# A change to a kernel

A Trainium2 kernel in raw Bass for eight cores. Each change is traced through the code before it is run; then its result is given, and at the end why.

## The inputs

From the reference program:

~~~python
D_MODEL = 2048
BATCH = 4
SEQ = 4096
DEPTH = 1
N_BRANCH = 2
BRANCH_WIDTH = 2048
GMLP_WIDTH = BRANCH_WIDTH
GMLP_GROUPS = 8
GMLP_GROUP_DIM = GMLP_WIDTH // GMLP_GROUPS
GMLP_CHUNK = 128
SSD_WIDTH = BRANCH_WIDTH
SSD_HEAD_DIM = 64
SSD_HEADS = SSD_WIDTH // SSD_HEAD_DIM
SSD_GROUPS = 8
SSD_HEADS_PER_GROUP = SSD_HEADS // SSD_GROUPS
SSD_STATE = 128
SSD_CONV = 4
SSD_CHUNK = 128
SSD_CONV_DIM = SSD_WIDTH + 2 * SSD_GROUPS * SSD_STATE
SSD_NORM_GROUP = SSD_WIDTH // SSD_GROUPS
IN_PROJ_DIM = 3 * GMLP_WIDTH + SSD_WIDTH + SSD_CONV_DIM + SSD_HEADS + N_BRANCH * D_MODEL
EPS = 1e-5
kernel_name = "hybrid_gmlp_ssd_gated_merge"
def setup_inputs(seed: int = 0) -> dict:
    key = jax.random.key(seed)
    ks = jax.random.split(key, 17)
    nrm = jax.random.normal
    x = nrm(ks[0], (BATCH, SEQ, D_MODEL), jnp.float32)
    norm_w = 1.0 + 0.02 * nrm(ks[1], (DEPTH, D_MODEL), jnp.float32)
    w_in = nrm(ks[2], (DEPTH, D_MODEL, IN_PROJ_DIM), jnp.float32) * D_MODEL ** -0.5
    b_gate = 0.02 * nrm(ks[3], (DEPTH, N_BRANCH, D_MODEL), jnp.float32)
    ln_v_w = 1.0 + 0.02 * nrm(ks[4], (DEPTH, GMLP_WIDTH), jnp.float32)
    ln_v_b = 0.02 * nrm(ks[5], (DEPTH, GMLP_WIDTH), jnp.float32)
    w_spatial = nrm(ks[6], (DEPTH, GMLP_GROUPS, GMLP_CHUNK, GMLP_CHUNK), jnp.float32) * GMLP_CHUNK ** -0.5
    b_spatial = 1.0 + 0.1 * nrm(ks[7], (DEPTH, GMLP_GROUPS, GMLP_CHUNK), jnp.float32)
    conv_w = jax.random.uniform(ks[8], (DEPTH, SSD_CONV, SSD_CONV_DIM), jnp.float32, -1.0, 1.0) * SSD_CONV ** -0.5
    conv_b = 0.02 * nrm(ks[9], (DEPTH, SSD_CONV_DIM), jnp.float32)
    dt0 = jnp.exp(jax.random.uniform(ks[10], (DEPTH, SSD_HEADS), jnp.float32, np.log(1e-3), np.log(1e-1)))
    dt_bias = dt0 + jnp.log(-jnp.expm1(-dt0))
    a_log = jnp.log(jax.random.uniform(ks[11], (DEPTH, SSD_HEADS), jnp.float32, 1.0, 16.0))
    d_skip = 1.0 + 0.1 * nrm(ks[12], (DEPTH, SSD_HEADS), jnp.float32)
    ssm_norm_w = 1.0 + 0.02 * nrm(ks[13], (DEPTH, SSD_WIDTH), jnp.float32)
    w_branch = nrm(ks[14], (DEPTH, N_BRANCH, BRANCH_WIDTH, D_MODEL), jnp.float32) * BRANCH_WIDTH ** -0.5
    w_out = nrm(ks[15], (DEPTH, D_MODEL, D_MODEL), jnp.float32) * D_MODEL ** -0.5
    final_norm_w = 1.0 + 0.02 * nrm(ks[16], (D_MODEL,), jnp.float32)
    return {"x": x, "norm_w": norm_w, "w_in": w_in, "b_gate": b_gate, "ln_v_w": ln_v_w, "ln_v_b": ln_v_b,
            "w_spatial": w_spatial, "b_spatial": b_spatial, "conv_w": conv_w, "conv_b": conv_b,
            "dt_bias": dt_bias, "a_log": a_log, "d_skip": d_skip, "ssm_norm_w": ssm_norm_w,
            "w_branch": w_branch, "w_out": w_out, "final_norm_w": final_norm_w}
~~~

## The kernel

This version passes the check below. Parts that the changes do not touch are left out, as marked.

~~~python
import numpy as np
from contextlib import ExitStack
import concourse.bass as bass
import concourse.mybir as mybir
from concourse.bass_utils import run_bass_kernel_spmd
F32 = mybir.dt.float32
BF16 = mybir.dt.bfloat16
AF = mybir.ActivationFunctionType
ALU = mybir.AluOpType
D = 2048
E = 2048
O1, O2, O3, O4 = 2048, 4096, 6144, 8192
OB = O4 + 2048
OC = OB + 1024
O5 = O4 + 4096
O6 = O5 + 32
EPS = 1e-5
NSLOT = 8
NXT = 3
NRS = 8
NCV = 3
NCA = 4
C_NW, C_LNW, C_LNB, C_CW, C_CB, C_SNW, C_BG, C_FW, C_DS, C_FLAG = 0, 16, 32, 48, 176, 208, 224, 256, 272, 288
NCOL = 289
NBLK = 176
# ... lines 26 to 43 left out
def is_main(p):
    return p >= 4
def pass_start(p):
    return 24.0 * p if p < 4 else 97.0 + 176.0 * (p - 4)
class Plan:
    def __init__(self):
        self.items = []
    def put(self, beat, *unit):
        self.items.append((beat, len(self.items), unit))
    def order(self):
        return [u for _, _, u in sorted(self.items)]
def conv_block(pl, t, p, n, i, silu):
    pl.put(t, "pj", p, n, i)
    pl.put(t + 1.05, "ev", p, n, i)
    pl.put(t + 1.3, "tp", p, n, i)
    pl.put(silu, "si", p, n, i)
# ... lines 60 to 80 left out
def plan_norm(pl, p, t_sq, step_sq, t_sc, step_sc):
    for k in range(16):
        pl.put(t_sq + k * step_sq, "sq", p, k)
        if p > 4:
            pl.put(t_sq + 0.6 + k * step_sq, "na", "x", p, k)
        if p <= 4 or k == 15:
            pl.put(t_sq + 1.2 + k * step_sq, "nx", p, k)
        pl.put(t_sc + k * step_sc, "sc", p, k)
    pl.put(t_sq + 1.3 + 15 * step_sq, "rs", p)
def plan_main(pl, p):
# ... lines 91 to 99 left out
    for cb in range(16):
# ... lines 101 to 108 left out
    for g in range(8):
# ... lines 110 to 126 left out
        pl.put(t + 7.4, "hb", p, g, 0)
        pl.put(t + 8.8, "hb", p, g, 1)
        pl.put(t + 9.0, "hb", p, g, 2)
        pl.put(t + 10.4, "hb", p, g, 3)
        pl.put(t + 7.9, "cb", p, g)
        pl.put(t + 8.2, "cm", p, g)
        for hl in range(4):
            pl.put(t + 9.2 + 0.5 * hl, "sg", p, g, hl)
            pl.put(t + 9.5 + 0.5 * hl, "re", p, g, hl)
        for j in range(2):
            pl.put(t + 11.2 + 0.01 * j, "eb", p, g, j)
        pl.put(t + 12.0, "ex", p, g)
        pl.put(t + 13.2, "yf", p, g)
        pl.put(t + 13.4, "yt", p, g)
        pl.put(t + 13.5, "sm", p, g)
        pl.put(t + 16.2, "yd", p, g)
        pl.put(t + 16.4, "yu", p, g)
        pl.put(t + 18.3, "ys", p, g)
# ... lines 145 to 167 left out
        pl.put(b - 2.7, "db", p)
        pl.put(b - 2.6, "dw", p)
        pl.put(b - 1.3, "dx", p)
        pl.put(b - 1.2, "de", p)
        pl.put(b + 0.9, "ac", p)
        pl.put(b + 1.0, "at", p)
    else:
        pl.put(b + 0.6, "da", p)
        pl.put(b + 0.8, "dt", p)
        pl.put(b + 2.6, "db", p)
        pl.put(b + 2.8, "dw", p)
        pl.put(b + 4.2, "dx", p)
        pl.put(b + 5.9, "de", p)
        pl.put(b + 0.2, "fh")
        pl.put(b + 5.0, "fH")
        pl.put(b + 4.6, "ac", p)
        pl.put(b + 4.7, "at", p)
def make_schedule():
    pl = Plan()
    plan_norm(pl, 0, -20.0, 0.5, -9.0, 0.5)
    pl.put(0.1, "su")
    pl.put(8.6, "k0", 0)
    pl.put(8.7, "k0", 1)
    pl.put(10.0, "kc")
    for p in range(4):
        plan_prefix(pl, p)
    for p in range(4, 8):
        plan_main(pl, p)
    for beat, _, u in sorted(pl.items):
        if u[0] == "sc" and u[1] < 4:
            pl.put(beat + 0.3, "xl", u[1] + 1, u[2])
        if u[0] == "sq" and u[1] > 4:
            pl.put(pass_start(u[1] - 1) + 98.2 + 2 * u[2], "xs", u[1], u[2])
        if u[0] == "ev" and u[2] == "o":
            b, d = pass_start(u[1]), u[3]
            pl.put(b + 130.0 + 4 * d if d < NRS else b + 161.5 + d - NRS, "xr", u[1], d)
    return pl.order(), {u: beat for beat, _, u in pl.items}
SCHED, BEAT = make_schedule()
CONVS = [u[1:] for u in SCHED if u[0] == "ev" and u[2] in ("x", "B", "C")]
CONV_AT = {v: i for i, v in enumerate(CONVS)}
WEIGHTS = []
# ... lines 209 to 213 left out
W_AT = {w: i for i, w in enumerate(WEIGHTS)}
def weight_given_back(w):
    p, name, i = w
    if name == "v":
        return ("vv", p, i // 4, 3)
    return ("pj", p, name, i)
def bank_given_back(u):
# ... lines 221 to 230 left out
    if k == "tr":
        return ("xd" if is_main(a[0]) else "xe",) + a
    if k == "st":
        return ("Hn", a[0], a[1], 2 * a[2] + 1 if is_main(a[0]) else 0)
    if k in ("nx", "nf", "da"):
        return ({"nx": "rq", "nf": "fq", "da": "d5"}[k], a[0])
    return ({"ch": "hoc", "vv": "bn", "mx": "mk", "k0": "rsw", "ac": "at1", "cb": "cm", "sg": "re", "eb": "E2",
             "yf": "yt", "yd": "yu", "yn": "ye"}[k],) + a
def released_by(u):
    k, a = u[0], u[1:]
    if k == "eb":
        return ("ex",) + a[:2]
    if k == "st":
        return ("hc", a[0], a[1], 2 * a[2] + 1 if is_main(a[0]) else 0)
    return ({"pj": "ev", "vv": "v1", "mx": "mk", "cb": "cm", "sg": "re", "yn": "ye", "ac": "at", "tr": "tv", "ch": "cx"}.get(k, k),) + a
LATE = {"tr": 0.9, "st": 0.7, "sg": 0.3, "vv": 0.4, "mx": 0.4}
def given_back_beat(u):
    return BEAT[released_by(u)] + LATE.get(u[0], 0.0)
def bank_plan():
    held, at, free = {}, {}, {}
    for u in SCHED:
        k = u[0]
        if k in ("pj", "ch", "vv", "mx", "k0", "ac", "cb", "sg", "eb", "yn", "tr", "st"):
            banks = [min((0, 1, 2, 3, 4, 7), key=lambda b: given_back_beat(held[b]) if b in held else -100.0)]
        elif k in ("yf", "yd"):
            banks = [5, 6]
        elif k == "nf" or k == "nx" and u[2] == (0 if u[1] <= 4 else 15):
            banks = [5]
        elif k == "da":
            banks = [6]
        else:
            continue
        at[u], free[u] = banks[0], []
        for b in banks:
            if b in held and bank_given_back(held[b]) not in free[u]:
                free[u].append(bank_given_back(held[b]))
            held[b] = u
    return at, free
BANK, BANK_FREE = bank_plan()
class Signals:
    def __init__(self, nc, es, known):
        self.nc, self.es, self.known = nc, es, known
        self.sems, self.value, self.count = {}, {}, {}
    def sem(self, kind):
        if kind not in self.sems:
            self.sems[kind] = self.es.enter_context(self.nc.semaphore("s_" + kind))
        return self.sems[kind]
    def on(self, kind, *key, by=1):
        n = self.value.get(kind, 0) + by
        self.value[kind] = n
        self.count[(kind,) + key] = n
        return self.sem(kind), by
    def at(self, kind, *key):
        return self.sem(kind), (self.known[(kind,) + key] if self.known else 1)
def build_program():
    known = {}
    for _ in range(2):
        nc, known = _build(known)
    return nc
def _build(known):
    nc = bass.Bass("TRN2", target_bir_lowering=False)
    x_all = nc.dram_tensor("x_all", [8, 128, 8192], F32, kind="ExternalInput").ap()
    wn = nc.dram_tensor("wn", [NBLK, 128, 2048], F32, kind="ExternalInput").ap()
    wdt_d = nc.dram_tensor("wdt", [128, 512], F32, kind="ExternalInput").ap()
    cols_d = nc.dram_tensor("cols", [128, NCOL], F32, kind="ExternalInput").ap()
    rows_d = nc.dram_tensor("rows", [128, 64], F32, kind="ExternalInput").ap()
    bsb_d = nc.dram_tensor("bsb", [128, 1024], F32, kind="ExternalInput").ap()
    wst_d = nc.dram_tensor("wst", [128, 1024], F32, kind="ExternalInput").ap()
    out_d = nc.dram_tensor("out", [4, 128, 8192], F32, kind="ExternalOutput").ap()
    with ExitStack() as es:
        sg = Signals(nc, es, known)
        on, at = sg.on, sg.at
        def sb(name, shape, dt):
            return es.enter_context(nc.sbuf_tensor("sb_" + name, shape, dt))
# ... lines 305 to 308 left out
        mg = vm[:].rearrange("p (k t) -> p k t", k=16)
# ... lines 310 to 313 left out
        cols = sb("cols", [128, NCOL], F32)
        rows = sb("rows", [128, 64], F32)
        ident = sb("ident", [128, 128], BF16)
        tri = sb("tri", [128, 128], BF16)
        ones = sb("ones", [128, 128], BF16)
        mask = sb("mask", [128, 128], F32)
        pick = sb("pick", [128, 32], BF16)
        pick64 = sb("pick64", [128, 32, 64], BF16)
        WgT = sb("WgT", [128, 8, 128], BF16)
        Kc = sb("Kc", [128, 16, 128], F32)
        hlast = sb("hlast", [128, 16, 4], BF16)
        wdt = sb("wdt", [128, 16, 32], BF16)
        negA = sb("negA", [128, 32], F32)
        H = sb("H", [128, 8, 256], F32)
# ... lines 328 to 340 left out
        scT = sb("scT", [128, 4, 512], BF16)
        dec = sb("dec", [128, 4, 512], F32)
        gat = dec[:].rearrange("p (a h) t -> p a h t", h=2)
        e2 = sb("e2", [128, 2, 512], F32)
        yac = sb("yac", [128, 2, 512], F32)
        yrs = sb("yrs", [128, 512], F32)
        acT = sb("acT", [128, 512], BF16)
        cbs = sb("cbs", [128, 512], F32)
        gz = sb("gz", [128, 2, 512], F32)
        gmx = sb("gmx", [128, 512], F32)
        acr = gmx
        xrs = sb("xrs", [128, 512], F32)
        dtt = sb("dtt", [128, 4, 32], F32)
        adt = sb("adt", [128, 4, 32], F32)
        adt_hi = sb("adt_hi", [128, 4, 4, 32], BF16)
        adt_lo = sb("adt_lo", [128, 4, 4, 32], BF16)
        acum = sb("acum", [128, 4, 32], F32)
        aend = sb("aend", [128, 4, 32], F32)
        w2 = sb("w2", [128, 4, 32], F32)
        edec = sb("edec", [128, 4, 32], F32)
        dtmp = sb("dtmp", [128, 4, 32], F32)
        vst = sb("vst", [128, 4, 4, 6], F32)
        mv = sb("mv", [128, 4, 2], F32)
        vrs = sb("vrs", [128, 2, 4], F32)
        ps = es.enter_context(nc.psum_tensor("ps", [128, 4096], F32))
        fout = [e2[:, 0, :], e2[:, 1, :], yac[:, 0, :], yac[:, 1, :]]
        frs = yrs
        def fo_place(p, d):
            return homes[d] if p == 7 else fout[d % 4]
        def fo_by_pool(p, d):
            return p == 7 and d % 3 == 2
# ... lines 372 to 382 left out
        def pb(b, lo=0, hi=512):
            return ps[:, b * 512 + lo:b * 512 + hi]
        def trbank(b):
            return pb(b).bitcast(BF16)[:, 0:768].rearrange("p (c n) -> p c n", c=2)
        y2 = ps[:, 5 * 512:7 * 512]
        def hT(p):
            return hT1 if p in (1, 3) else hT0
        def bc(ap, n):
            return ap.unsqueeze(len(ap.shape)).broadcast_to(list(ap.shape) + [n])
        dtb_bc = rows[:, 0:32].unsqueeze(1).broadcast_to([128, 4, 32])
        negA_bc = negA[:].unsqueeze(1).broadcast_to([128, 4, 32])
        def wview(w):
            return ring[:, W_AT[w] % NSLOT, :]
        def xtile(u):
            return homes[u[2]] if u[1] > 4 else xnew[:, u[2], :]
        def back2(p, g):
            return (p, g - 2) if g >= 2 else (p - 1, 6 + g)
        def back1(p, g):
            return (p, g - 1) if g else (p - 1, 7)
        def sync(e):
# ... lines 403 to 409 left out
            for u in SCHED:
# ... lines 411 to 415 left out
                elif u[0] == "xs":
# ... lines 417 to 421 left out
                    if k % 2 == 0:
                        e.wait_ge(*at("pj", p - 1, "g0", k // 2))
                    e.dma_start(out=homes[k], in_=x_all[p][:, k * 512:(k + 1) * 512]).then_inc(*on("xl%d" % k, p, by=16))
                elif u[0] == "xr":
                    _, p, d = u
                    if d == 0:
                        e.wait_ge(*at("ga", p, 15))
                    if d < NRS:
                        e.wait_ge(*at("pj", p, "g0", 8 + d))
                    else:
                        e.wait_ge(*at("xn", p, d - NRS))
                    e.dma_start(out=residual[d % NRS], in_=x_all[p][:, d * 512:(d + 1) * 512]).then_inc(
                        *on("xr%d" % (d % NRS), p, d, by=16))
                elif u[0] == "fo":
                    _, p, d = u
                    e.wait_ge(*at("fp" if fo_by_pool(p, d) else "fo", p, d))
                    e.dma_start(out=out_d[p - 4][:, d * 512:(d + 1) * 512], in_=fo_place(p, d)).then_inc(
                        *on("out%d" % (d % 4), p, d, by=16))
            for d in range(12, 16):
                e.wait_ge(*at("out%d" % (d % 4), 7, d))
        def gpsimd(e):
            def load(i):
                p, name, n = WEIGHTS[i]
                if i >= NSLOT:
                    e.wait_ge(*at(*weight_given_back(WEIGHTS[i - NSLOT])))
                e.dma_start(out=ring[:, i % NSLOT, :], in_=wn[block_of(name, n)]).then_inc(
                    *on("w%d" % (i % NSLOT), WEIGHTS[i], by=16))
            e.memset(ones[:], 1.0).then_inc(*on("const", "ones"))
            for i in range(NSLOT):
                if i < 2:
# ... lines 452 to 482 left out
        def tensor(e):
            def bank(u):
                for ev in BANK_FREE[u]:
                    e.wait_ge(*at(*ev))
                return BANK[u]
            def weights_here(w):
                e.wait_ge(*at("w%d" % (W_AT[w] % NSLOT), w))
                return wview(w)
            e.wait_ge(*at("const", "ones"))
            for u in SCHED:
# ... lines 493 to 575 left out
                elif k == "db":
                    _, p = u
                    if p == 0:
                        e.wait_ge(*at("const", "tri"))
                    e.wait_ge(*at("d4", p))
                    for c in range(4):
                        for lhs, o in ((tri, 128), (ones, 256)):
                            e.matmul(pb(6, o + c * 32, o + c * 32 + 32), lhsT=lhs[:], rhs=adt_hi[:, c, 0, :],
                                     start=True, stop=False)
                            m = e.matmul(pb(6, o + c * 32, o + c * 32 + 32), lhsT=lhs[:], rhs=adt_lo[:, c, 0, :],
                                         start=False, stop=True)
                    m.then_inc(*on("db", p))
                elif k == "ac":
                    _, p = u
                    b = bank(u)
                    e.wait_ge(*at("d4", p))
                    for c in range(4):
                        o = pb(b, c * 128, (c + 1) * 128)
                        for src, first in ((adt_hi, True), (adt_lo, False)):
                            m = e.matmul(o, lhsT=src[:, c, :, :].rearrange("p r h -> p (r h)"), rhs=tri[:],
                                         start=first, stop=not first)
                    m.then_inc(*on("ac", p))
                elif k == "tr":
                    _, p, g, q = u
                    par = g % 2
                    trb = trbank(bank(u))
                    if p == 0 and g == 0:
                        e.wait_ge(*at("const", "ident"))
                    e.wait_ge(*at("si", p, "B", g))
                    for c in (2 * q, 2 * q + 1):
# ... lines 606 to 608 left out
                        m = e.transpose(trb[:, c % 2, 256:384], BTg[:, par, cs], ident[:])
                    m.then_inc(*on("tr", p, g, q))
                elif k == "st":
                    _, p, g, q = u
# ... lines 613 to 618 left out
                    else:
                        e.wait_ge(*at("xe", p, g, 1))
                        for c in range(4):
                            m = e.matmul(pb(b, 0, 256), lhsT=btok[:, c, :], rhs=xdec[:, c, :], start=(c == 0), stop=(c == 3))
                    m.then_inc(*on("st", p, g, q))
                elif k == "cb":
                    _, p, g = u
                    par = g % 2
                    b = bank(u)
                    e.wait_ge(*at("si", p, "C", g))
                    for c in range(4):
                        cs = slice(c * 128, (c + 1) * 128)
                        m = e.matmul(pb(b, c * 128, (c + 1) * 128), lhsT=BTg[:, par, cs], rhs=CTg[:, par, cs],
                                     start=True, stop=True)
                    m.then_inc(*on("cb", p, g))
                elif k == "sg":
                    _, p, g, hl = u
                    h = 4 * g + hl
                    b = bank(u)
                    if p == 4 and h == 0:
                        e.wait_ge(*at("c_pick"))
                    if h == 0:
                        e.wait_ge(*at("at3", p))
                    e.matmul(pb(b), lhsT=pick[:, h:h + 1].broadcast_to([128, 128]), rhs=acT[:], start=True, stop=True).then_inc(
                        *on("sg", p, g, hl))
                elif k == "eb":
                    _, p, g, j = u
                    h = 4 * g + 2 * j
                    b = bank(u)
                    e.matmul(pb(b), lhsT=pick64[:, h:h + 2, :].rearrange("p h n -> p (h n)"), rhs=acT[:], start=True, stop=True).then_inc(
                        *on("eb", p, g, j))
                elif k == "yf":
                    _, p, g = u
                    par = g % 2
                    bank(u)
                    e.wait_ge(*at("hb", p, g, 3))
                    for c in range(4):
# ... lines 656 to 660 left out
                elif k == "yd":
                    _, p, g = u
                    bank(u)
                    e.wait_ge(*at("sm", p, g))
                    e.wait_ge(*at("xd", p, g, 1))
                    for c in range(4):
# ... lines 667 to 688 left out
        def scalar(e):
            for u in SCHED:
# ... lines 691 to 815 left out
                elif k == "si":
# ... lines 817 to 823 left out
                    if old[0] >= 0:
                        e.wait_ge(*at("tr", *old, 1))
                    if old[0] >= 4:
                        if n == "C":
# ... lines 828 to 830 left out
                        else:
                            e.wait_ge(*at("yu", *old))
                    e.activation(out=dst, in_=cacc[:, CONV_AT[v] % NCA, :], func=AF.Silu).then_inc(*on("si", *v))
                elif k == "at":
                    _, p = u
                    e.wait_ge(*at("ac", p))
                    if p > 4:
                        e.wait_ge(*at("eb", p - 1, 7, 1))
                    e.copy(out=acT[:], in_=pb(BANK[("ac", p)])).then_inc(*on("at0", p))
                elif k == "hb":
                    _, p, g, c = u
                    if c:
                        e.wait_ge(*at("Hn", p, g, c - 1))
                    else:
                        e.wait_ge(*(at("Hflag") if p == 4 else at("Hn", p - 1, g, 3)))
                        if back2(p, g)[0] >= 4:
                            e.wait_ge(*at("yf", *back2(p, g)))
                        if g == 0 and p > 4:
                            e.wait_ge(*at("nf", p - 1))
                    e.copy(out=Hbf[:, g % 2, c, :], in_=H[:, g, :]).then_inc(*on("hb", p, g, c))
                elif k == "re":
                    _, p, g, hl = u
                    e.wait_ge(*at("sg", p, g, hl))
                    if g:
                        e.wait_ge(*at("sm", p, g - 1))
                    elif p > 4:
                        e.wait_ge(*at("mg", p - 1, 15))
                    if g == 0 and hl == 0:
                        e.wait_ge(*at("d5", p))
                    b = BANK[("sg", p, g, hl)]
                    for c in range(4):
                        m = e.activation(out=dec[:, hl, c * 128:(c + 1) * 128], in_=pb(b, c * 128, (c + 1) * 128), func=AF.Relu,
                                         bias=acum[:, c, 4 * g + hl:4 * g + hl + 1], scale=-1.0)
                    m.then_inc(*on("re", p, g, hl))
                elif k == "ex":
                    _, p, g = u
                    if g:
                        e.wait_ge(*at("yv", p, g - 1))
                    elif p > 4:
                        e.wait_ge(*at("out0", p - 1, 12))
                        e.wait_ge(*at("out1", p - 1, 13))
                    for j in range(2):
                        e.wait_ge(*at("eb", p, g, j))
                        e.activation(out=e2[:, j, :], in_=pb(BANK[("eb", p, g, j)]), func=AF.Exp).then_inc(
                            *on("E2", p, g, j))
                    e.wait_ge(*at("re", p, g, 3))
                    e.activation(out=dec[:], in_=dec[:], func=AF.Exp, scale=-1.0).then_inc(*on("ex", p, g))
                elif k == "ys":
                    _, p, g = u
                    e.wait_ge(*at("yg", p, g))
                    e.wait_ge(*(at("yn", p, g - 1) if g else at("nx", 4, 15) if p == 4 else at("nf", p - 1)))
                    e.activation(out=sqp[:], in_=yac[:], func=AF.Square).then_inc(*on("ys", p, g))
                elif k == "ye":
                    _, p, g = u
                    e.wait_ge(*at("yn", p, g))
                    if g:
                        e.wait_ge(*at("yo", p, g - 1, 1))
# ... lines 888 to 918 left out
        def vector(e):
            for u in SCHED:
                k = u[0]
                if k == "sc":
                    _, p, kc = u
                    e.wait_ge(*at("xl%d" % u[2], u[1]))
                    if kc == 0:
# ... lines 926 to 928 left out
                        elif p > 4:
                            e.wait_ge(*at("pj", p - 1, "g1", 15))
                        elif p >= 2:
                            e.wait_ge(*at("pj", p - 2, "B", 7))
                    e.scalar_tensor_tensor(out=hT(p)[:, kc, :], in0=xtile(u), scalar=cols[:, C_NW + kc:C_NW + kc + 1],
                                           in1=xrs[:], op0=ALU.mult, op1=ALU.mult).then_inc(*on("hT", p, kc))
                elif k == "su":
                    e.wait_ge(*at("kws"))
                    e.tensor_copy(out=WgT[:], in_=ws32).then_inc(*on("wg0"))
                    e.wait_ge(*at("const", "ident"))
                    e.tensor_tensor(out=pick[:], in0=ident[:, 0:32], in1=ident[:, 64:96], op=ALU.add).then_inc(*on("c_pick0"))
                    e.wait_ge(*at("c_pick0"))
                    e.tensor_tensor(out=pick[:], in0=pick[:], in1=ident[:, 96:128], op=ALU.add).then_inc(*on("c_pick1"))
                    e.wait_ge(*at("c_pick1"))
                    e.tensor_copy(out=pick64[:], in_=bc(pick[:], 64)).then_inc(*on("c_pick"))
                elif k == "na":
                    _, what, p, i = u
                    src = sqp[:, i % 2, :] if what == "x" else fsq[i % 4]
                    last = 15 if what == "x" else 13
                    if 0 < i <= last:
                        e.wait_ge(*at("sqp" if what == "x" else "fsq", p, i))
                        if i > 1:
                            e.wait_ge(*at("na", what, p, i - 1))
                        e.tensor_tensor(out=nacc[what], in0=nacc[what], in1=src, op=ALU.add).then_inc(*on("na", what, p, i))
                    if i == last:
                        e.wait_ge(*at("na", what, p, i))
                        e.tensor_copy(out=sqp[:, 0, :], in_=nacc[what]).then_inc(*on("nh0", what, p))
                        e.wait_ge(*at("nh0", what, p))
                        e.tensor_tensor(out=sqp[:, 1, :], in0=nacc[what], in1=sqp[:, 0, :], op=ALU.subtract).then_inc(
                            *on("nh", what, p))
                elif k == "kc":
# ... lines 960 to 965 left out
                elif k == "dt":
# ... lines 967 to 971 left out
                    else:
                        e.wait_ge(*at("krows"))
                    e.tensor_tensor(out=dtmp[:], in0=p6, in1=dtb_bc, op=ALU.add).then_inc(*on("d1", p))
                    e.wait_ge(*at("d3", p))
                    if p == 0:
                        e.tensor_scalar(out=negA[:], in0=negA[:], scalar1=-1.0, scalar2=None, op0=ALU.mult).then_inc(
                            *on("negA"))
                        e.wait_ge(*at("negA"))
                    e.tensor_tensor(out=adt[:], in0=dtt[:], in1=negA_bc, op=ALU.mult).then_inc(*on("d3b", p))
                    e.wait_ge(*at("d3b", p))
                    if p > 4:
                        e.wait_ge(*at("ac", p - 1))
                    elif p:
                        e.wait_ge(*at("db", p - 1))
                    adt4 = adt[:].unsqueeze(2).broadcast_to([128, 4, 4, 32])
                    e.tensor_copy(out=adt_hi[:], in_=adt4).then_inc(*on("d3c", p))
                    e.wait_ge(*at("d3c", p))
                    e.tensor_tensor(out=adt_lo[:], in0=adt4, in1=adt_hi[:], op=ALU.subtract).then_inc(*on("d4", p))
                elif k == "dw":
                    _, p = u
                    e.wait_ge(*at("d5", p))
                    if not is_main(p):
                        for c in (2, 1, 0):
                            if c < 2:
                                e.wait_ge(*at("de%d" % (c + 1), p))
                            e.tensor_tensor(out=aend[:, c, :], in0=aend[:, c, :], in1=aend[:, c + 1, :],
                                            op=ALU.add).then_inc(*on("de%d" % c, p))
                        e.wait_ge(*at("de0", p))
                    e.tensor_tensor(out=dtmp[:], in0=aend[:], in1=acum[:], op=ALU.subtract).then_inc(*on("d6", p))
                elif k == "dx":
                    _, p = u
# ... lines 1003 to 1015 left out
                elif k == "ev":
# ... lines 1017 to 1035 left out
                    elif n == "o":
                        e.wait_ge(*at("pj", p, n, i))
                        e.wait_ge(*at("xr%d" % (i % NRS), p, i))
                        if i == 0:
                            e.wait_ge(*at("pj", p, "b1", 15))
                        e.tensor_tensor(out=xnew[:, i, :], in0=residual[i % NRS], in1=pb(b), op=ALU.add).then_inc(*on("xn", p, i))
                elif k == "tp":
                    v = u[1:]
# ... lines 1044 to 1047 left out
                    for t in (0, 1, 2):
                        if t:
                            e.wait_ge(*at("ct%d" % (t - 1), *v))
                        e.scalar_tensor_tensor(out=cacc[:, m % NCA, :], in0=xpre[:, m % NCV, t:t + 512],
                                               scalar=cols[:, C_CW + 32 * t + ci:C_CW + 32 * t + ci + 1],
                                               in1=cacc[:, m % NCA, :], op0=ALU.mult, op1=ALU.add).then_inc(
                            *on("ct" if t == 2 else "ct%d" % t, *v))
                elif k == "at":
                    _, p = u
                    e.wait_ge(*at("at0", p))
                    if p > 4:
                        e.wait_ge(*at("ga", p - 1, 15))
                    b = BANK[("ac", p)] * 512
                    e.tensor_tensor(out=acr[64:128, :], in0=ps[64:128, b:b + 512], in1=acT[64:128, :],
                                    op=ALU.subtract).then_inc(*on("at1", p))
                    e.wait_ge(*at("at1", p))
                    e.tensor_copy(out=acT[64:128, :], in_=acr[64:128, :]).then_inc(*on("at2", p))
                    e.wait_ge(*at("at2", p))
                    e.tensor_tensor(out=acT[96:128, :], in0=acr[96:128, :], in1=acT[96:128, :], op=ALU.subtract).then_inc(
                        *on("at3", p))
                elif k == "tv":
                    _, p, g, q = u
                    cq = slice(2 * q, 2 * q + 2)
                    hg = slice(4 * g, 4 * g + 4)
                    old = back1(p, g)
                    trb = trbank(BANK[("tr", p, g, q)])
                    xtk = trb[:, :, 0:256].rearrange("p c (h n) -> p c h n", h=4)
                    e.wait_ge(*at("tr", p, g, q))
                    if g == 0:
                        e.wait_ge(*at("d8", p))
                    if old[0] >= 0:
                        e.wait_ge(*at("st", *old, q if is_main(old[0]) else 0))
                    e.tensor_copy(out=btok[:, cq, :], in_=trb[:, :, 256:384]).then_inc(*on("bt", p, g, q))
                    e.tensor_tensor(out=xdec[:, cq, :].rearrange("p c (h n) -> p c h n", h=4), in0=xtk,
# ... lines 1082 to 1112 left out
                    e.tensor_tensor(out=H[:, g, :], in0=H[:, g, :], in1=pb(BANK[("st", p, g, c // 2)], c % 2 * 256, c % 2 * 256 + 256),
                                    op=ALU.add).then_inc(*on("Hn", p, g, c))
                elif k == "cm":
                    _, p, g = u
                    e.wait_ge(*at("cb", p, g))
                    if p == 4 and g == 0:
                        e.wait_ge(*at("const", "mask"))
                    if g:
                        e.wait_ge(*at("sm", p, g - 1))
                    elif p > 4:
                        e.wait_ge(*at("sm", p - 1, 7))
                    e.tensor_tensor(out=cbs[:].rearrange("p (c t) -> p c t", c=4),
                                    in0=pb(BANK[("cb", p, g)]).rearrange("p (c t) -> p c t", c=4),
                                    in1=mask[:].unsqueeze(1).broadcast_to([128, 4, 128]), op=ALU.mult).then_inc(
                        *on("cm", p, g))
                elif k == "yt":
                    _, p, g = u
                    e.wait_ge(*at("yf", p, g))
                    e.wait_ge(*at("E2", p, g, 1))
                    e2f = e2[:].rearrange("p j t -> p (j t)")
                    e.tensor_tensor(out=e2f, in0=e2f, in1=y2, op=ALU.mult).then_inc(*on("yt", p, g))
                elif k == "sm":
                    _, p, g = u
                    e.wait_ge(*at("ex", p, g))
                    e.wait_ge(*at("cm", p, g))
                    if g:
                        e.wait_ge(*at("yd", p, g - 1))
                    elif p > 4:
                        e.wait_ge(*at("yd", p - 1, 7))
                    e.tensor_tensor(out=scT[:], in0=dec[:], in1=cbs[:].unsqueeze(1).broadcast_to([128, 4, 512]),
                                    op=ALU.mult).then_inc(*on("sm", p, g))
                elif k == "yu":
                    _, p, g = u
# ... lines 1146 to 1181 left out
                elif k == "nv":
# ... lines 1183 to 1193 left out
                    e.wait_ge(*at("n4", p))
                    e.wait_ge(*at("v1", p, 3, 3))
                    for c in range(4):
                        e.tensor_scalar(out=vn[:, c, :], in0=vn[:, c, :], scalar1=vrs[:, 0, c:c + 1],
                                        scalar2=vrs[:, 1, c:c + 1], op0=ALU.mult, op1=ALU.add).then_inc(*on("vn", p, c))
                elif k == "mk":
                    _, p, cb = u
                    b = BANK[("mx", p, cb)]
                    e.wait_ge(*at("mx", p, cb))
                    if cb == 0:
                        e.wait_ge(*(at("Kc", 15) if p == 4 else at("fo", p - 1, 15)))
                        e.wait_ge(*at("at3", p))
                    if cb or p > 4:
                        e.wait_ge(*at("ga", *((p, cb - 1) if cb else (p - 1, 15))))
                    else:
                        e.wait_ge(*at("hT", 4, 15))
                    e.scalar_tensor_tensor(out=gmx[:].rearrange("p (c t) -> p c t", c=4),
                                           in0=pb(b).rearrange("p (c t) -> p c t", c=4),
                                           scalar=cols[:, C_LNW + cb:C_LNW + cb + 1],
                                           in1=Kc[:, cb, :].unsqueeze(1).broadcast_to([128, 4, 128]),
                                           op0=ALU.mult, op1=ALU.add).then_inc(*on("mk", p, cb))
                    e.wait_ge(*at("mk", p, cb))
                    e.wait_ge(*at("gm", p, cb))
                    e.tensor_tensor(out=yT[:, cb, :], in0=gz[:, cb % 2, :], in1=gmx[:], op=ALU.mult).then_inc(*on("ga", p, cb))
                elif k == "fo" and not fo_by_pool(*u[1:]):
                    _, p, d = u
# ... lines 1220 to 1233 left out
def _blk(W, c0, n=128):
    w = W[:, c0:c0 + n].reshape(16, 128, n).transpose(1, 0, 2)
    return np.ascontiguousarray(w).reshape(128, 16 * n)
def _col(v):
    v = np.asarray(v, np.float32)
    return v.reshape(-1, 128).T
# ... lines 1240 to 1281 left out
def _xtiles(xb, t0):
    seg = xb[t0:t0 + 2048]
    a = seg.reshape(4, 512, 16, 128).transpose(0, 3, 2, 1)
    return np.ascontiguousarray(a).reshape(4, 128, 8192)
_NC_CACHE = {}
# ... lines 1287 to 1311 left out
~~~

## The check

Each version is built for the chip and then run in the instruction-level simulator with its race detector on. The run must end, and the outputs must be finite and agree with the reference within bounds. A version can fail by a data race, a semaphore race, a deadlock, NaN or inf, wrong values, a read of memory that it has not written, or a refusal by the build. The simulator fills memory that was never written with NaN and refuses most reads of bytes that still belong to an earlier tile. The race detector takes semaphore waits and drains, with what follows from them, as order. Queue order serves between TensorE's matmuls and transposes, except in the row-tile case below; on another engine it does not order a compute instruction's write after an earlier compute instruction's read, whatever the distance. It also counts as data races, when nothing orders them, two engines on one PSUM bank and 32-partition quadrant, reads included; two matmuls from different row tiles of one tiling mode into one bank and quadrant; and two Pool instructions in which different Q7 cores both read or both write the same 16 partitions, the cores being counted from each operand's start partition. A wait on an engine's compute instruction covers its earlier compute instructions. Most reads of SBUF or PSUM bytes last written under another tensor's name are refused, padding included.

## Change 1, to the kernel above

~~~diff
--- before.py
+++ after.py
@@ -130,12 +130,11 @@
         pl.put(t + 10.4, "hb", p, g, 3)
         pl.put(t + 7.9, "cb", p, g)
         pl.put(t + 8.2, "cm", p, g)
+        pl.put(t + 2.8 if g or p > 4 else t + 6.0, "br", p, g)
+        pl.put(t + 7.6, "ee", p, g)
         for hl in range(4):
-            pl.put(t + 9.2 + 0.5 * hl, "sg", p, g, hl)
-            pl.put(t + 9.5 + 0.5 * hl, "re", p, g, hl)
-        for j in range(2):
-            pl.put(t + 11.2 + 0.01 * j, "eb", p, g, j)
-        pl.put(t + 12.0, "ex", p, g)
+            pl.put(t + 8.3 + 0.7 * hl, "re", p, g, hl)
+        pl.put(t + 11.4, "ex", p, g)
         pl.put(t + 13.2, "yf", p, g)
         pl.put(t + 13.4, "yt", p, g)
         pl.put(t + 13.5, "sm", p, g)
@@ -171,6 +170,7 @@
         pl.put(b - 1.2, "de", p)
         pl.put(b + 0.9, "ac", p)
         pl.put(b + 1.0, "at", p)
+        pl.put(b + 1.1, "as", p)
     else:
         pl.put(b + 0.6, "da", p)
         pl.put(b + 0.8, "dt", p)
@@ -182,6 +182,7 @@
         pl.put(b + 5.0, "fH")
         pl.put(b + 4.6, "ac", p)
         pl.put(b + 4.7, "at", p)
+        pl.put(b + 4.8, "as", p)
 def make_schedule():
     pl = Plan()
     plan_norm(pl, 0, -20.0, 0.5, -9.0, 0.5)
@@ -234,23 +235,21 @@
         return ("Hn", a[0], a[1], 2 * a[2] + 1 if is_main(a[0]) else 0)
     if k in ("nx", "nf", "da"):
         return ({"nx": "rq", "nf": "fq", "da": "d5"}[k], a[0])
-    return ({"ch": "hoc", "vv": "bn", "mx": "mk", "k0": "rsw", "ac": "at1", "cb": "cm", "sg": "re", "eb": "E2",
+    return ({"ch": "hoc", "vv": "bn", "mx": "mk", "k0": "rsw", "ac": "at0", "cb": "cm",
              "yf": "yt", "yd": "yu", "yn": "ye"}[k],) + a
 def released_by(u):
     k, a = u[0], u[1:]
-    if k == "eb":
-        return ("ex",) + a[:2]
     if k == "st":
         return ("hc", a[0], a[1], 2 * a[2] + 1 if is_main(a[0]) else 0)
-    return ({"pj": "ev", "vv": "v1", "mx": "mk", "cb": "cm", "sg": "re", "yn": "ye", "ac": "at", "tr": "tv", "ch": "cx"}.get(k, k),) + a
-LATE = {"tr": 0.9, "st": 0.7, "sg": 0.3, "vv": 0.4, "mx": 0.4}
+    return ({"pj": "ev", "vv": "v1", "mx": "mk", "cb": "cm", "yn": "ye", "ac": "at", "tr": "tv", "ch": "cx"}.get(k, k),) + a
+LATE = {"tr": 0.9, "st": 0.7, "vv": 0.4, "mx": 0.4}
 def given_back_beat(u):
     return BEAT[released_by(u)] + LATE.get(u[0], 0.0)
 def bank_plan():
     held, at, free = {}, {}, {}
     for u in SCHED:
         k = u[0]
-        if k in ("pj", "ch", "vv", "mx", "k0", "ac", "cb", "sg", "eb", "yn", "tr", "st"):
+        if k in ("pj", "ch", "vv", "mx", "k0", "ac", "cb", "yn", "tr", "st"):
             banks = [min((0, 1, 2, 3, 4, 7), key=lambda b: given_back_beat(held[b]) if b in held else -100.0)]
         elif k in ("yf", "yd"):
             banks = [5, 6]
@@ -291,6 +290,7 @@
     nc = bass.Bass("TRN2", target_bir_lowering=False)
     x_all = nc.dram_tensor("x_all", [8, 128, 8192], F32, kind="ExternalInput").ap()
     wn = nc.dram_tensor("wn", [NBLK, 128, 2048], F32, kind="ExternalInput").ap()
+    acd = nc.dram_tensor("acd", [4, 32, 512], F32, kind="Internal").ap()
     wdt_d = nc.dram_tensor("wdt", [128, 512], F32, kind="ExternalInput").ap()
     cols_d = nc.dram_tensor("cols", [128, NCOL], F32, kind="ExternalInput").ap()
     rows_d = nc.dram_tensor("rows", [128, 64], F32, kind="ExternalInput").ap()
@@ -317,8 +317,6 @@
         tri = sb("tri", [128, 128], BF16)
         ones = sb("ones", [128, 128], BF16)
         mask = sb("mask", [128, 128], F32)
-        pick = sb("pick", [128, 32], BF16)
-        pick64 = sb("pick64", [128, 32, 64], BF16)
         WgT = sb("WgT", [128, 8, 128], BF16)
         Kc = sb("Kc", [128, 16, 128], F32)
         hlast = sb("hlast", [128, 16, 4], BF16)
@@ -344,16 +342,15 @@
         e2 = sb("e2", [128, 2, 512], F32)
         yac = sb("yac", [128, 2, 512], F32)
         yrs = sb("yrs", [128, 512], F32)
-        acT = sb("acT", [128, 512], BF16)
+        acT = sb("acT", [32, 512], F32)
         cbs = sb("cbs", [128, 512], F32)
         gz = sb("gz", [128, 2, 512], F32)
         gmx = sb("gmx", [128, 512], F32)
-        acr = gmx
         xrs = sb("xrs", [128, 512], F32)
         dtt = sb("dtt", [128, 4, 32], F32)
         adt = sb("adt", [128, 4, 32], F32)
-        adt_hi = sb("adt_hi", [128, 4, 4, 32], BF16)
-        adt_lo = sb("adt_lo", [128, 4, 4, 32], BF16)
+        adt_hi = sb("adt_hi", [128, 4, 32], BF16)
+        adt_lo = sb("adt_lo", [128, 4, 32], BF16)
         acum = sb("acum", [128, 4, 32], F32)
         aend = sb("aend", [128, 4, 32], F32)
         w2 = sb("w2", [128, 4, 32], F32)
@@ -432,6 +429,22 @@
                         e.wait_ge(*at("xn", p, d - NRS))
                     e.dma_start(out=residual[d % NRS], in_=x_all[p][:, d * 512:(d + 1) * 512]).then_inc(
                         *on("xr%d" % (d % NRS), p, d, by=16))
+                elif u[0] == "as":
+                    _, p = u
+                    e.wait_ge(*at("at0", p))
+                    e.dma_start(out=acd[p - 4], in_=acT[:]).then_inc(*on("as", p, by=16))
+                elif u[0] == "br":
+                    _, p, g = u
+                    if g:
+                        e.wait_ge(*at("sm", p, g - 1))
+                    else:
+                        e.wait_ge(*at("as", p))
+                        if p > 4:
+                            e.wait_ge(*at("mg", p - 1, 15))
+                        else:
+                            e.wait_ge(*at("Kc", 15))
+                    e.dma_start(out=dec[:], in_=acd[p - 4][4 * g:4 * g + 4].unsqueeze(0).broadcast_to([128, 4, 512])).then_inc(
+                        *on("br", p, g, by=16))
                 elif u[0] == "fo":
                     _, p, d = u
                     e.wait_ge(*at("fp" if fo_by_pool(p, d) else "fo", p, d))
@@ -580,9 +593,9 @@
                     e.wait_ge(*at("d4", p))
                     for c in range(4):
                         for lhs, o in ((tri, 128), (ones, 256)):
-                            e.matmul(pb(6, o + c * 32, o + c * 32 + 32), lhsT=lhs[:], rhs=adt_hi[:, c, 0, :],
+                            e.matmul(pb(6, o + c * 32, o + c * 32 + 32), lhsT=lhs[:], rhs=adt_hi[:, c, :],
                                      start=True, stop=False)
-                            m = e.matmul(pb(6, o + c * 32, o + c * 32 + 32), lhsT=lhs[:], rhs=adt_lo[:, c, 0, :],
+                            m = e.matmul(pb(6, o + c * 32, o + c * 32 + 32), lhsT=lhs[:], rhs=adt_lo[:, c, :],
                                          start=False, stop=True)
                     m.then_inc(*on("db", p))
                 elif k == "ac":
@@ -590,9 +603,9 @@
                     b = bank(u)
                     e.wait_ge(*at("d4", p))
                     for c in range(4):
-                        o = pb(b, c * 128, (c + 1) * 128)
+                        o = ps[0:32, b * 512 + c * 128:b * 512 + (c + 1) * 128]
                         for src, first in ((adt_hi, True), (adt_lo, False)):
-                            m = e.matmul(o, lhsT=src[:, c, :, :].rearrange("p r h -> p (r h)"), rhs=tri[:],
+                            m = e.matmul(o, lhsT=src[:, c, :], rhs=tri[:],
                                          start=first, stop=not first)
                     m.then_inc(*on("ac", p))
                 elif k == "tr":
@@ -631,22 +644,6 @@
                         m = e.matmul(pb(b, c * 128, (c + 1) * 128), lhsT=BTg[:, par, cs], rhs=CTg[:, par, cs],
                                      start=True, stop=True)
                     m.then_inc(*on("cb", p, g))
-                elif k == "sg":
-                    _, p, g, hl = u
-                    h = 4 * g + hl
-                    b = bank(u)
-                    if p == 4 and h == 0:
-                        e.wait_ge(*at("c_pick"))
-                    if h == 0:
-                        e.wait_ge(*at("at3", p))
-                    e.matmul(pb(b), lhsT=pick[:, h:h + 1].broadcast_to([128, 128]), rhs=acT[:], start=True, stop=True).then_inc(
-                        *on("sg", p, g, hl))
-                elif k == "eb":
-                    _, p, g, j = u
-                    h = 4 * g + 2 * j
-                    b = bank(u)
-                    e.matmul(pb(b), lhsT=pick64[:, h:h + 2, :].rearrange("p h n -> p (h n)"), rhs=acT[:], start=True, stop=True).then_inc(
-                        *on("eb", p, g, j))
                 elif k == "yf":
                     _, p, g = u
                     par = g % 2
@@ -835,8 +832,9 @@
                     _, p = u
                     e.wait_ge(*at("ac", p))
                     if p > 4:
-                        e.wait_ge(*at("eb", p - 1, 7, 1))
-                    e.copy(out=acT[:], in_=pb(BANK[("ac", p)])).then_inc(*on("at0", p))
+                        e.wait_ge(*at("as", p - 1))
+                    b = BANK[("ac", p)] * 512
+                    e.copy(out=acT[:], in_=ps[0:32, b:b + 512]).then_inc(*on("at0", p))
                 elif k == "hb":
                     _, p, g, c = u
                     if c:
@@ -848,31 +846,31 @@
                         if g == 0 and p > 4:
                             e.wait_ge(*at("nf", p - 1))
                     e.copy(out=Hbf[:, g % 2, c, :], in_=H[:, g, :]).then_inc(*on("hb", p, g, c))
-                elif k == "re":
-                    _, p, g, hl = u
-                    e.wait_ge(*at("sg", p, g, hl))
-                    if g:
-                        e.wait_ge(*at("sm", p, g - 1))
-                    elif p > 4:
-                        e.wait_ge(*at("mg", p - 1, 15))
-                    if g == 0 and hl == 0:
-                        e.wait_ge(*at("d5", p))
-                    b = BANK[("sg", p, g, hl)]
-                    for c in range(4):
-                        m = e.activation(out=dec[:, hl, c * 128:(c + 1) * 128], in_=pb(b, c * 128, (c + 1) * 128), func=AF.Relu,
-                                         bias=acum[:, c, 4 * g + hl:4 * g + hl + 1], scale=-1.0)
-                    m.then_inc(*on("re", p, g, hl))
-                elif k == "ex":
+                elif k == "ee":
                     _, p, g = u
                     if g:
                         e.wait_ge(*at("yv", p, g - 1))
                     elif p > 4:
                         e.wait_ge(*at("out0", p - 1, 12))
                         e.wait_ge(*at("out1", p - 1, 13))
+                    e.wait_ge(*at("br", p, g))
                     for j in range(2):
-                        e.wait_ge(*at("eb", p, g, j))
-                        e.activation(out=e2[:, j, :], in_=pb(BANK[("eb", p, g, j)]), func=AF.Exp).then_inc(
-                            *on("E2", p, g, j))
+                        for r in range(2):
+                            m = e.activation(out=e2[64 * r:64 * r + 64, j, :], in_=dec[64 * r:64 * r + 64, 2 * j + r, :], func=AF.Exp)
+                    m.then_inc(*on("E2", p, g))
+                elif k == "re":
+                    _, p, g, hl = u
+                    if g == 0 and hl == 0:
+                        e.wait_ge(*at("d5", p))
+                    if hl == 0:
+                        e.wait_ge(*at("E2", p, g))
+                    for c in range(4):
+                        cs = slice(c * 128, (c + 1) * 128)
+                        m = e.activation(out=dec[:, hl, cs], in_=dec[:, hl, cs], func=AF.Relu,
+                                         bias=acum[:, c, 4 * g + hl:4 * g + hl + 1], scale=-1.0)
+                    m.then_inc(*on("re", p, g, hl))
+                elif k == "ex":
+                    _, p, g = u
                     e.wait_ge(*at("re", p, g, 3))
                     e.activation(out=dec[:], in_=dec[:], func=AF.Exp, scale=-1.0).then_inc(*on("ex", p, g))
                 elif k == "ys":
@@ -935,12 +933,6 @@
                 elif k == "su":
                     e.wait_ge(*at("kws"))
                     e.tensor_copy(out=WgT[:], in_=ws32).then_inc(*on("wg0"))
-                    e.wait_ge(*at("const", "ident"))
-                    e.tensor_tensor(out=pick[:], in0=ident[:, 0:32], in1=ident[:, 64:96], op=ALU.add).then_inc(*on("c_pick0"))
-                    e.wait_ge(*at("c_pick0"))
-                    e.tensor_tensor(out=pick[:], in0=pick[:], in1=ident[:, 96:128], op=ALU.add).then_inc(*on("c_pick1"))
-                    e.wait_ge(*at("c_pick1"))
-                    e.tensor_copy(out=pick64[:], in_=bc(pick[:], 64)).then_inc(*on("c_pick"))
                 elif k == "na":
                     _, what, p, i = u
                     src = sqp[:, i % 2, :] if what == "x" else fsq[i % 4]
@@ -983,10 +975,9 @@
                         e.wait_ge(*at("ac", p - 1))
                     elif p:
                         e.wait_ge(*at("db", p - 1))
-                    adt4 = adt[:].unsqueeze(2).broadcast_to([128, 4, 4, 32])
-                    e.tensor_copy(out=adt_hi[:], in_=adt4).then_inc(*on("d3c", p))
+                    e.tensor_copy(out=adt_hi[:], in_=adt[:]).then_inc(*on("d3c", p))
                     e.wait_ge(*at("d3c", p))
-                    e.tensor_tensor(out=adt_lo[:], in0=adt4, in1=adt_hi[:], op=ALU.subtract).then_inc(*on("d4", p))
+                    e.tensor_tensor(out=adt_lo[:], in0=adt[:], in1=adt_hi[:], op=ALU.subtract).then_inc(*on("d4", p))
                 elif k == "dw":
                     _, p = u
                     e.wait_ge(*at("d5", p))
@@ -1052,19 +1043,6 @@
                                                scalar=cols[:, C_CW + 32 * t + ci:C_CW + 32 * t + ci + 1],
                                                in1=cacc[:, m % NCA, :], op0=ALU.mult, op1=ALU.add).then_inc(
                             *on("ct" if t == 2 else "ct%d" % t, *v))
-                elif k == "at":
-                    _, p = u
-                    e.wait_ge(*at("at0", p))
-                    if p > 4:
-                        e.wait_ge(*at("ga", p - 1, 15))
-                    b = BANK[("ac", p)] * 512
-                    e.tensor_tensor(out=acr[64:128, :], in0=ps[64:128, b:b + 512], in1=acT[64:128, :],
-                                    op=ALU.subtract).then_inc(*on("at1", p))
-                    e.wait_ge(*at("at1", p))
-                    e.tensor_copy(out=acT[64:128, :], in_=acr[64:128, :]).then_inc(*on("at2", p))
-                    e.wait_ge(*at("at2", p))
-                    e.tensor_tensor(out=acT[96:128, :], in0=acr[96:128, :], in1=acT[96:128, :], op=ALU.subtract).then_inc(
-                        *on("at3", p))
                 elif k == "tv":
                     _, p, g, q = u
                     cq = slice(2 * q, 2 * q + 2)
@@ -1128,7 +1106,7 @@
                 elif k == "yt":
                     _, p, g = u
                     e.wait_ge(*at("yf", p, g))
-                    e.wait_ge(*at("E2", p, g, 1))
+                    e.wait_ge(*at("E2", p, g))
                     e2f = e2[:].rearrange("p j t -> p (j t)")
                     e.tensor_tensor(out=e2f, in0=e2f, in1=y2, op=ALU.mult).then_inc(*on("yt", p, g))
                 elif k == "sm":
@@ -1202,7 +1180,6 @@
                     e.wait_ge(*at("mx", p, cb))
                     if cb == 0:
                         e.wait_ge(*(at("Kc", 15) if p == 4 else at("fo", p - 1, 15)))
-                        e.wait_ge(*at("at3", p))
                     if cb or p > 4:
                         e.wait_ge(*at("ga", *((p, cb - 1) if cb else (p - 1, 15))))
                     else:
~~~

### Trace

**Step 1. Inventory.**
- Schedule: `sg` and `eb` go. `br` (t+2.8, or t+6.0 for p=4 g=0) and `ee` (t+7.6) come. `re` moves to t+8.3 + 0.7·hl, `ex` to t+11.4, and `as` follows `at`.
- Bank plan: `sg`, `eb` leave the pool of six banks; `ac` is given back by `at0`.
- Memory: DRAM `acd` [4,32,512] is new; `pick`, `pick64`, `acr` go; `acT` becomes [32,512] F32; `adt_hi`, `adt_lo` become [128,4,32].
- Sync: `as` stores `acT`; `br` loads `dec` by broadcast.
- Tensor: `db`, `ac` operands are reshaped; `ac` writes partitions 0..31.
- Scalar: `at` copies 32 rows, `ee` makes `e2` from `dec`, `re` works in place.
- Vector: the pick building and the `at` split go; `dt`, `yt`, `mk` waits and operands change.

**Step 2. Do the numbers stay the same?** `ac` uses lhsT `src[:, c, :]` [128,32] and rhs `tri` [128,128], giving [32,128] at columns 128c. Row h holds the cumulative sum of head h. Per c, hi has start=True and lo accumulates immediately. The next c clears the quadrant's bits, but the earlier c is finished by then, so its data stays (the Trainium skill, PSUM: only bits are cleared). c=0, 1 and 3 behave alike. The old three-part bf16 split is replaced by an fp32 copy, so precision does not fall.

`acd[p - 4][4*g:4*g+4]` is [4,512], broadcast to [128,4,512]. For g=0 it takes heads 0..3, for g=3 heads 12..15, for g=7 heads 28..31. This matches `4 * g + hl`.

The old `eb` put head 4g+2j on rows 0..63 and head 4g+2j+1 on rows 64..127. The new `e2[64*r:64*r+64, j, :]` reads `dec[64*r.., 2*j+r, :]`: j=0 gives heads 0 and 1, j=1 gives heads 2 and 3. The layout is the same. `re` still computes Relu(acum − a) and `ex` exp(−·).

**Step 3. Are the new operands legal?** The DMAs touch SBUF and DRAM only, fp32 to fp32, so no cast is asked of HWDGE. The source repeats and the destination names each element once; the skill's DMA page allows a repeated source. Each descriptor count is far below 65,535. Scalar reads PSUM partitions 0..31, exactly what `ac` wrote. The starts at 0 and 64 agree for input and output in `ee`. `acT` grows by 1 KiB while `pick64` alone frees 4 KiB, so space closes.

**Step 4. acT and acd.** Does `at` overwrite `acT` while the store reads it? At p=5, `e.wait_ge(*at("as", p - 1))` waits for 16, the full first store; at p=7 it waits for 48. Stores on the one `as` semaphore cannot overlap, because store p waits `at0` p, which came after the completion of store p−1. `br` g=0 waits `as` p, and later g follow on the same sequencer after that passed wait. So `acd` is written in full before it is read.

**Step 5. dec under the load.** g=1: `br` waits `sm` (p,0), which reads `dec` after waiting `ex` (p,0). `ex` follows `re` 3, and `re` 0 follows E2, whose wait covers the `ee` reads. All earlier users are covered, and g=7 is the same.

For g=0, p=5, `mg` (4,15) covers earlier vector work, including `sm` (4,7), and the gates it reads. The gate writers are in lines left out, but `mg` is the wait that the old `re` used as well.

For p=4 the old path went through `at3`, a vector event that covered all earlier vector work. Is the lost order needed? `br` now waits `Kc` 15 directly. `as` also leads back through `at0`, `ac` and `d4`, a vector event of this pass. Setup use of `dec` before that is covered. Any other alias is unseen.

**Step 6. Is the br semaphore race free?** br(p,g) is issued after sm(p,g−1), which came after `ee` had waited for the full count of br(p,g−1). Across passes `mg` (p−1,15) follows `sm` (p−1,7) on the vector queue. Values run 16, 32, … 512 with one load in flight.

**Step 7. Scalar hazards inside a group.** `ee` waits `br`. `re` 0 waits `E2` (p,g), incremented on the last of four activations, so the write after the reads is ordered. `re` in place reads and writes the same addresses. `ex` waits `re` 3. `acum` is ready through `d5` at g=0. Rewriting `acum` next pass involves left-out lines; the keys `re` and `ex` still exist.

`e2`: at g=3 `ee` waits `yv` (p,2). At g=0, p>4 it waits `out0` 12 and `out1` 13, the last stores from `e2[:, 0]` and `e2[:, 1]`. `yt` waits the new three-part key `E2`, which matches `on("E2", p, g)`.

**Step 8. Removed names.** `at1`..`at3`, `sg`, `eb` and `c_pick` have no printed waiter left. `mk` loses `at3`, which guarded `acr`, an alias of `gmx` that is gone; its `ga` wait stays. `adt_hi` is protected by `ac` (p−1), after `db` on the tensor queue. `ident` is still awaited by `tr` at p=0.

**Step 9. Banks.** `ac` is read by scalar alone, so `at0` suffices as its release. `released_by` maps it to `at`, still in BEAT. The selection differs, but each claim appends the release of the former holder. Two consumers fewer lowers pressure.

**Step 10. Can the queues deadlock?** `br` sits on sync behind `as` if t+2.8 > b+1.1 (p>4) and t+6.0 > b+4.8 (p=4). That needs t above about b−1.2 for g=0. The lines that set t are left out. The later special offset 6.0 for p=4 fits a t near b.

`br` waiting `sm` (p,g−1) depends only on earlier loads. It may delay output stores but needs none of them.

`ee` at t+7.6 waits for stores 12 and 13 of the previous pass, where `ex` waited at t+12.0. If vector `fo` 13 lay behind vector work that waits on scalar units after `ee`, a cycle would close. The `fo` beats are left out, so this stays a possibility. `ee` waiting `yv` (g−1) is similar, though `ys` at t+18.3 bounds `yv` from above and suits a spacing near 12.

**Step 11. Weighing.** No printed line gives a fault. The riskiest new access is the broadcast load over `dec`, closed by `e.wait_ge(*at("sm", p, g - 1))` and, at g=0, by `mg` or `Kc`. The remaining danger is a queue cycle through the earlier `ee` or a `br` ahead of `as`, both resting on unseen beats. The forecast is a pass, with deadlock as the main alternative.

Verdict before the run: it passes the check (chance of passing: 77 in 100).

### Result

The version passed the check.

## Why change 1 passed

A near version failed with a data race:

~~~text
RaceCondition: Single-core race (core 0)
WRITE(sb_dec) without proper synchronization with prior op READ(sb_dec) which is Activation instruction #631, but this WRITE is only synchronized with Activation instructions through #624.
Prior Instruction I-20795 : ACT Activation out=[dt.float32@sb_e2_set:[[1024, 64], [1, 512]]] in=[dt.float32@sb_dec_set:[[2048, 64], [1, 512]], 0, 1, 0] func=ActivationFunctionType.Exp 
Current Instruction I-20803 : ACT Activation out=[dt.float32@sb_dec_set:[[2048, 128], [1, 128]]] in=[dt.float32@sb_dec_set:[[2048, 128], [1, 128]], dt.float32@sb_acum_set:[[128, 128], [1, 1]], -1, 0] func=ActivationFunctionType.Relu 
~~~

From that version to this one:

~~~diff
--- before.py
+++ after.py
@@ -863,4 +863,6 @@
                     if g == 0 and hl == 0:
                         e.wait_ge(*at("d5", p))
+                    if hl == 0:
+                        e.wait_ge(*at("E2", p, g))
                     for c in range(4):
                         cs = slice(c * 128, (c + 1) * 128)
~~~

The easiest place to break is on ScalarE. `ee` reads `dec` with four `Exp` activations, and `re` then overwrites `dec` in place on the same engine. `if hl == 0: e.wait_ge(*at("E2", p, g))` orders the two. `m.then_inc(*on("E2", p, g))` sits on the last of the four reads, and a wait on an engine's compute instruction covers its earlier compute instructions. The wait at hl 0 therefore also serves hl 1 to 3.

The near version differs only by that wait. Its message names I-20795, an `Exp` from 64 partitions of `dec` into `e2`, as the read, and I-20803, a `Relu` writing 128 partitions by 128 columns of `dec`, as the write. The read is Activation instruction #631, but the write was synchronized only through #624.

The deciding rule is the check's own: on an engine other than TensorE, queue order does not order a compute instruction's write after an earlier compute instruction's read. The other direction is closed by `e.wait_ge(*at("br", p, g))` before the reads. Within a pass, the next load into `dec` waits `sm` of the previous group, which follows `ex`, `re` and so `E2`; at group 0 the load waits `mg` or `Kc` instead.

On a chip. No chip run of this version is shown, and a pass in the simulator leaves that open.

The trace in hindsight. The forecast was right. Step 7 decided it: `ee` waits for the load, `re` 0 waits for `E2`, and `ex` waits for `re` 3. The near version's race confirms that the `E2` wait is needed. One statement in step 10 is false: that `br` waiting `sm` (p,g−1) depends only on earlier loads and needs no output store. For p>4 and g=1, `sm` (p,0) follows `ex` and `ee` (p,0), and `ee` waits `out0` 12 and `out1` 13 of the previous pass, stores that the same sync queue issues. They must stand ahead of `br` (p,1) in that queue, or it deadlocks. Steps 5 and 6 rest partly on `mg`, whose queue and place are in left-out lines. Step 10 rests on left-out beats, and its "suits a spacing near 12" is a guess. The pass settles the doubts of step 10 for this schedule: neither a `br` ahead of `as`, nor a `br` ahead of those stores, nor the earlier `ee` closed a cycle. It also settles, in the simulator, step 5's doubt about an unseen alias of `dec`.

To carry over. When a change makes one ScalarE instruction overwrite in place a buffer that earlier ScalarE instructions read, look for a wait on the last of those reads before the first write. This check does not accept ScalarE queue order for a write after a read.
